# A change to a kernel

A Trainium2 kernel in raw Bass. Each change is traced through the code before it is run; then its result is given, and at the end why.

## The inputs

From the reference program:

~~~python
D_MODEL = 1024
BATCH = 1
SEQ = 512
DEPTH = 1
DEC_BATCH = 8
DEC_SEQ = 4
PAST_LEN = 4096
PAGE_SIZE = 128
HG_HEADS = 8
HG_DK = 128
HG_DV = 128
HG_WIDTH = HG_HEADS * HG_DK
HG_CHUNK = 64
SC_WIDTH = 1024
CONV_W = 3
N_GROUPS = 4
EXPERTS_PER_GROUP = 8
N_EXPERTS = N_GROUPS * EXPERTS_PER_GROUP
TOP_K = 2
D_EXPERT = 256
PLE_DIM = 256
EPS = 1e-6
IN_SIZES = (HG_WIDTH, HG_WIDTH, HG_WIDTH, HG_WIDTH, SC_WIDTH, SC_WIDTH, SC_WIDTH, D_MODEL, D_MODEL)
IN_COLS = 4 * HG_WIDTH + 3 * SC_WIDTH + 2 * D_MODEL
kernel_name = 'hgrn2_shortconv_hiermoe_ple_decode_step'
_drawn_inputs = setup_inputs
def setup_inputs(seed: int = 0) -> dict:
    key = jax.random.key(seed)
    ks = jax.random.split(key, 32)
    nrm = lambda k, shape, s=1.0: jax.random.normal(k, shape, jnp.float32) * s
    gain = lambda k, shape: 1.0 + 0.01 * jax.random.normal(k, shape, jnp.float32)
    return {
        'x_prompt': nrm(ks[0], (BATCH, SEQ, D_MODEL)),
        'x_sample': nrm(ks[1], (DEC_BATCH, DEC_SEQ, D_MODEL)),
        'state_hgrn': nrm(ks[2], (DEPTH, DEC_BATCH, HG_HEADS, HG_DK, HG_DV), 0.5),
        'state_conv': nrm(ks[3], (DEPTH, DEC_BATCH, CONV_W - 1, SC_WIDTH)),
        'p_prompt': nrm(ks[4], (DEPTH, BATCH, SEQ, PLE_DIM)),
        'p_sample': nrm(ks[5], (DEPTH, DEC_BATCH, DEC_SEQ, PLE_DIM)),
        'g_mix': gain(ks[6], (DEPTH, D_MODEL)),
        'w_in': nrm(ks[7], (DEPTH, D_MODEL, IN_COLS), D_MODEL ** -0.5),
        'hg_lower': nrm(ks[8], (DEPTH, HG_WIDTH)),
        'g_hg_out': gain(ks[9], (DEPTH, HG_WIDTH)),
        'w_br_a': nrm(ks[10], (DEPTH, HG_WIDTH, D_MODEL), HG_WIDTH ** -0.5),
        'w_conv': nrm(ks[11], (DEPTH, CONV_W, SC_WIDTH), CONV_W ** -0.5),
        'w_br_b': nrm(ks[12], (DEPTH, SC_WIDTH, D_MODEL), SC_WIDTH ** -0.5),
        'w_out': nrm(ks[13], (DEPTH, D_MODEL, D_MODEL), D_MODEL ** -0.5),
        'g_ffn': gain(ks[14], (DEPTH, D_MODEL)),
        'w_router_group': nrm(ks[15], (DEPTH, D_MODEL, N_GROUPS), D_MODEL ** -0.5),
        'b_router_group': nrm(ks[16], (DEPTH, N_GROUPS), 0.01),
        'w_router_expert': nrm(ks[17], (DEPTH, D_MODEL, N_EXPERTS), D_MODEL ** -0.5),
        'b_router_expert': nrm(ks[18], (DEPTH, N_EXPERTS), 0.01),
        'w_gate': nrm(ks[19], (DEPTH, N_EXPERTS, D_MODEL, D_EXPERT), D_MODEL ** -0.5),
        'w_up': nrm(ks[20], (DEPTH, N_EXPERTS, D_MODEL, D_EXPERT), D_MODEL ** -0.5),
        'w_down': nrm(ks[21], (DEPTH, N_EXPERTS, D_EXPERT, D_MODEL), D_EXPERT ** -0.5),
        'g_ple': gain(ks[22], (DEPTH, D_MODEL)),
        'w_ple_gate': nrm(ks[23], (DEPTH, D_MODEL, D_MODEL), D_MODEL ** -0.5),
        'w_ple_proj': nrm(ks[24], (DEPTH, PLE_DIM, D_MODEL), PLE_DIM ** -0.5),
        'g_final': gain(ks[25], (D_MODEL,)),
    }
def setup_inputs(seed=0):
    import zlib
    import numpy as np
    out = dict(_drawn_inputs(seed))
    spreads = {}
    factors = {'g_hg_out': 21.247,
     'b_router_expert': 9.715,
     'g_ple': 64.0,
     'g_final': 31.052,
     'g_ffn': 5.115,
     'b_router_group': 8.0}
    for name, (base, spread) in spreads.items():
        noise = np.random.default_rng([zlib.crc32(name.encode()), seed]).standard_normal(out[name].shape)
        drawn = base * np.exp(spread * noise) if base else spread * noise
        out[name] = __import__('jax').numpy.asarray(drawn.astype(out[name].dtype))
    for name, factor in factors.items():
        out[name] = (out[name] * factor).astype(out[name].dtype)
    return out
~~~

## The kernel

This version passes the check below. Parts that the changes do not touch are left out, as marked.

~~~python
from contextlib import ExitStack
import numpy as np
import concourse.bass as bass
from concourse import mybir
F32 = mybir.dt.float32
I32 = mybir.dt.int32
U32 = mybir.dt.uint32
U8 = mybir.dt.uint8
ALU = mybir.AluOpType
ACT = mybir.ActivationFunctionType
AX = mybir.AxisListType
P = 128
D = 1024
KT = D // P
TP = 512
NB, TB = 8, 4
TS = NB * TB
T = TP + TS
HF = T // 2
TOK = [128, 128, 128, 128, TS]
NT = len(TOK)
NH, DK = 8, 128
GH = 4
NC = TP // P
LEV = 7
NE, NG, EG = 32, 4, 8
DE = 256
PLE = 256
EPS = 1e-6
CAP = 128
RANKS = 640
FAR = 1 << 20
UW = 2 + TP + NB * (TB + 2)
COL = dict(q=0, fg=1024, v=2048, og=3072, cb=4096, cc=5120, ch=6144, ga=7168, gb=8192)
MIX = [("hT", KT * T), ("X", GH * T), ("cum", GH * T), ("Q", GH * T), ("V", NT * 512), ("Kl", GH * T),
       ("Ql", GH * HF), ("A", GH * T), ("qc", GH * T), ("ktT", 5 * 512), ("U", GH * UW), ("C", KT * T),
       ("oT", KT * T), ("m", KT * T), ("S", GH * P), ("S0", 2 * NB * P), ("Vb", NB * P), ("tmp", 2 * T)]
def schedule():
    ev = [("xT", t) for t in range(NT)]
    def tiles(kind, g):
        return [(kind, j) for j in (range(NT) if kind == "v" else range(4 * g, 4 * g + 4))]
    def front(g):
        return [*tiles("fg", g), ("gates", g), *tiles("q", g), ("qprep", g),
                *[("v", (g, t)) for t in range(NT)]]
    def attention(g):
        steps = [[("kT", g), ("lev", (g, 0))]]
        for l in range(LEV):
            steps.append([("sc", (g, l))] + ([("lev", (g, l + 1))] if l + 1 < LEV else []))
        steps.append([("diag", g)])
        for h in range(4 * g, 4 * g + 4):
            steps += [[("stA", h)], [("stB", h)]]
        return steps
    def weave(steps, fill):
        out, n = [], 0
        for i, s in enumerate(steps):
            out += s
            upto = (i + 1) * len(fill) // len(steps)
            out += fill[n:upto]
            n = upto
        return out
    ev += front(0)
    ev += weave(attention(0), [x for g in range(2) for k in ("cc", "ch", "cb") for x in tiles(k, g)])
    ev += [("cvout", 0)]
    ev += front(1)
    ev += weave(attention(1), [("stat", j) for j in range(4)] + tiles("og", 0) + tiles("gb", 0) + tiles("yb", 0)
                + tiles("gb", 1) + tiles("yb", 1))
    ev += [("stat", j) for j in range(4, 8)] + tiles("og", 1)
    for g in range(2):
        ev += tiles("ga", g)
        for i, e in enumerate(tiles("ya", g)):
            ev += [e] + ([("pT", t) for t in range(NT) if t % 4 == i] if g == 0 else [])
    return ev + [("pp", 0), ("pp", 1)]
TILE_KINDS = {"xT", "fg", "q", "v", "cc", "ch", "cb", "stat", "og", "gb", "yb", "ga", "ya"}
class Count:
    def __init__(self, by=1):
        self.n, self.by = 0, by
    def next(self):
        self.n += self.by
        return self.n
def layer(nc, a, o):
    ev = schedule()
    chunks, chunk_of, last_tile = [], {}, {}
    tile_no, n = {}, 0
    for kind, x in ev:
        if kind not in TILE_KINDS:
            continue
        tile_no[kind, x] = n
        if kind not in ("xT", "stat"):
            g = x[0] if kind == "v" else x // 4
            if kind in ("yb", "ya"):
                key = (kind, g, a["w_br_b" if kind == "yb" else "w_br_a"][0][:, 512 * g:512 * g + 512])
            else:
                key = (kind, g, a["w_in"][0][:, COL[kind] + 512 * g:COL[kind] + 512 * g + 512])
            if not chunks or chunks[-1][:2] != key[:2]:
# ... lines 95 to 105 left out
    def use(key, b):
        bank_use[key] = (b, used[b])
        used[b] += 1
    for kind, x in ev:
# ... lines 110 to 127 left out
    with ExitStack() as ctx:
        def sb(name, shape, dt=F32):
            return ctx.enter_context(nc.sbuf_tensor(name, shape, dt))
        def sem(name):
            return ctx.enter_context(nc.semaphore(name))
        W = sb("weights", [P, 2, KT, 512])
        arena = sb("arena", [P, sum(s for _, s in MIX)])
        R, at = {}, 0
        for name, size in MIX:
            R[name] = arena[:, at:at + size]
            R[name + "@"] = at
            at += size
        def area(off, size):
            return arena[:, off:off + size]
        hT = R["hT"].rearrange("p (k t) -> p k t", k=KT)
        X, cum, Q, A, qc, Kl = (R[k].rearrange("p (h t) -> p h t", h=GH) for k in ("X", "cum", "Q", "A", "qc", "Kl"))
        Ql = R["Ql"].rearrange("p (h t) -> p h t", h=GH)
        V = R["V"].rearrange("p (n d) -> p n d", n=NT)
        ktT = R["ktT"][:, 0:2048].rearrange("p (h c d) -> p h c d", h=GH, c=NC)
        ktTs = R["ktT"][:, 2048:2560].rearrange("p (h d) -> p h d", h=GH)
        U = R["U"].rearrange("p (j t) -> p j t", j=GH)
        SG = R["U"][:, 0:GH * T].rearrange("p (j t) -> p j t", j=GH)
        C, oT, m = (R[k].rearrange("p (k t) -> p k t", k=KT) for k in ("C", "oT", "m"))
        S = R["S"].rearrange("p (c d) -> p c d", c=NC)
        S0 = R["S0"].rearrange("p (s b d) -> p s b d", s=2, b=NB)
        Vb = R["Vb"].rearrange("p (b d) -> p b d", b=NB)
        tmp = R["tmp"].rearrange("p (s t) -> p s t", s=2)
        xt = area(R["C@"], NT * D).rearrange("p (n d) -> p n d", n=NT)
        cs = area(R["m@"], D)
        tab0 = area(R["m@"] + D, NE * RANKS * 4 // P).bitcast(I32)
        ident = sb("ident", [P, P])
        ones = sb("ones", [P, P])
        lmask = sb("level_masks", [P, LEV, 256], U8)
        smask = sb("sample_masks", [TS, 2, 16], U8)
        small = sb("small_consts", [P, 64])
        bmask, iota, tokno = small[:, 0:8], small[:, 8:40], small[:, 40:45]
        keep = sb("scan_keep", [P, TS])
        lmask_f = area(R["m@"] + 2 * D + P, LEV * 256)
        smask_f = area(R["m@"] + 2 * D + P + LEV * 256, 32)[0:TS]
        rows = area(R["m@"] + 2 * D, P)[0:48, :]
        gain = sb("gain_cols", [P, 48])
        cst = sb("conv_hist", [P, KT, 16])
        ul = sb("conv_tail", [P, KT, 18])
# ... lines 171 to 173 left out
        El = sb("exp_last", [P, GH, NC + NB])
        eps = sb("eps", [P, 2])
        tails = area(R["tmp@"], D)
        ew = [area(i * 6144, 6144) for i in range(2)]
        wgu = [e[:, 0:4096].rearrange("p (k n) -> p k n", k=KT) for e in ew]
# ... lines 179 to 204 left out
        pT = area(R["C@"] + NT * PLE, 2 * T).rearrange("p (k t) -> p k t", k=2)
# ... lines 206 to 215 left out
        M = area(at, NT * NE).rearrange("p (t e) -> p t e", t=NT)
# ... lines 217 to 238 left out
        ps = ctx.enter_context(nc.psum_tensor("ps", [P, 8, 512], F32))
        h2_dram = nc.dram_tensor("h2_rows", [T, D], F32).ap()
        y_dram = nc.dram_tensor("expert_rows", [2 * T, D], F32).ap()
        tab_dram = nc.dram_tensor("route_table", [NE * RANKS, 4], I32).ap()
# ... lines 243 to 253 left out
        d2p = sem("dve_to_pe")
# ... lines 255 to 266 left out
        tails_ready, tails_out = sem("tails_ready"), sem("tails_out")
        def waits_tile(eng, kind, x):
            n = tile_no[kind, x]
            eng.wait_ge(tile_ready[n % 2], n // 2 + 1)
            return 2 * (n % 2), tile_freed[n % 2]
        def after_tile(eng, kind, x):
            n = tile_no[kind, x]
            eng.wait_ge(tile_freed[n % 2], n // 2 + 1)
        def full(eng, key):
            b, i = bank_use[key]
            eng.wait_ge(bank_ready[b], i + 1)
            return b, bank_freed[b]
        def after_banks(eng, keys):
            last = {}
            for key in keys:
                b, i = bank_use[key]
                last[b] = i + 1
            for b, i in last.items():
                eng.wait_ge(bank_freed[b], i)
        def rsqrt(v, link, x, y, u):
            link(v.tensor_scalar(y.bitcast(I32), x.bitcast(I32), -0.5, float(0x5F3759DF), ALU.mult, ALU.add))
            for _ in range(3):
                link(v.tensor_tensor(u, y, y, ALU.mult))
                link(v.tensor_tensor(u, u, x, ALU.mult))
                link(v.tensor_scalar(u, u, -0.5, 1.5, ALU.mult, ALU.add))
                link(v.tensor_tensor(y, y, u, ALU.mult))
        def rstd(v, link, sums, r):
            link(v.tensor_scalar(sums, sums, 1.0 / D, EPS, ALU.mult, ALU.add))
            rsqrt(v, link, sums, r, nw[0:r.shape[0], 0:r.shape[1]])
        def halves(b):
            return ps[:, b:b + 2, 0:HF]
        def split(x):
            return x.rearrange("p (s t) -> p s t", s=2)
        def tok(t):
            return slice(t * P, t * P + TOK[t])
        def lvl(x, l, heads=True):
            hs = 64 >> l
            if hs <= 2:
                return x.rearrange("p h (b two i) -> p (h b) two i", two=2, i=hs)
            return x[:, :, 0:TP].rearrange("p h (b two i) -> p h b two i", two=2, i=hs)
        def lvq(l):
            hs = 64 >> l
            if hs <= 2:
                return Ql.rearrange("p h (b i) -> p (h b) i", i=hs)
            return Ql[:, :, 0:256].rearrange("p h (b i) -> p h b i", i=hs)
        def ple_proj(pe, t, b):
            for k in range(2):
                for c in range(2):
                    ins = nc.tensor.matmul(ps[0:TOK[t], b + c, :], pT[:, k, tok(t)], wpp[:, k, 512 * c:512 * c + 512],
                                           start=(k == 0), stop=(k == 1))
            ins.then_inc(pp_ready, 1)
        with nc.Block() as block:
# ... lines 319 to 329 left out
                def load_chunk():
                    c = n_chunk[0]
                    n_chunk[0] += 1
                    if c >= 2:
                        last = last_tile[c - 2]
                        sp.wait_ge(tile_ready[last % 2], last // 2 + 1)
                    sp.dma_start(W[:, c % 2], chunks[c][2].rearrange("(k p) n -> p k n", p=P)).then_inc(w_loaded[c % 2], 16)
# ... lines 337 to 401 left out
            def _(act):
                step, d2a_n = Count(), Count()
                def link(ins):
                    ins.then_inc(act_step, 1)
                    act.wait_ge(act_step, step.next())
                def from_dve():
                    act.wait_ge(d2a, d2a_n.next())
                from_dve()
                for kind, x in ev:
# ... lines 411 to 415 left out
                    elif kind == "fg":
                        b, freed = waits_tile(act, kind, x)
                        if x >= 4:
                            for h in range(GH):
                                full(act, ("diag", 0, h))
                            full(act, ("diags", 0))
                        nc.scalar.activation(split(X[:, x % 4, :]), halves(b), ACT.Copy).then_inc(freed, 1)
                    elif kind in ("q", "og"):
                        b, freed = waits_tile(act, kind, x)
                        from_dve()
                        nc.scalar.activation(split(tmp[:, x % 2, :]), halves(b), ACT.Tanh, scale=0.5).then_inc(a2d, 1)
                    elif kind == "v":
                        b, freed = waits_tile(act, kind, x)
                        g, t = x
                        if g:
# ... lines 431 to 433 left out
                    elif kind == "gates":
                        from_dve()
                        link(nc.scalar.activation(qc, qc, ACT.Exp))
                        nc.scalar.activation(Kl, qc, ACT.Ln, bias=eps[:, 1:2]).then_inc(a2d, 1)
                        from_dve()
                        nc.scalar.activation(X, X, ACT.Exp).then_inc(a2d, 1)
                    elif kind == "qprep":
                        from_dve()
                        nc.scalar.activation(qc, cum, ACT.Exp).then_inc(a2d, 1)
                        nc.scalar.activation(El[:, :, 0:NC], cum[:, :, P - 1:TP:P], ACT.Exp).then_inc(a2d, 1)
                        nc.scalar.activation(El[:, :, NC:NC + NB], cum[:, :, TP + TB - 1:T:TB], ACT.Exp).then_inc(a2d, 1)
                        from_dve()
                        nc.scalar.activation(Kl, Kl, ACT.Exp).then_inc(a2d, 1)
# ... lines 447 to 454 left out
                    elif kind == "lev":
# ... lines 456 to 460 left out
                        k = lvl(Kl, l)
                        k = k[:, :, 0, :] if len(k.shape) == 4 else k[:, :, :, 0, :]
                        nc.scalar.activation(k, k, ACT.Exp).then_inc(a2d, 1)
                    elif kind == "stB":
                        b, freed = full(act, ("o", x))
                        nc.scalar.activation(oT[:, x, 0:TP], ps[:, b, :], ACT.Copy).then_inc(freed, 1)
                        b, freed = full(act, ("os", x))
                        nc.scalar.activation(oT[:, x, TP:T], ps[:, b, 0:TS], ACT.Copy).then_inc(freed, 1)
                    elif kind == "cc":
                        b, freed = waits_tile(act, kind, x)
                        nc.scalar.activation(split(C[:, x, :]), halves(b), ACT.Copy).then_inc(freed, 1)
                    elif kind == "ch":
                        j = x % 4
                        u = U[:, j, :]
                        from_dve()
                        nc.scalar.activation(u[:, 2:2 + TP], C[:, x, 0:TP], ACT.Copy).then_inc(a2d, 1)
                        us = u[:, 2 + TP:UW].rearrange("p (b t) -> p b t", b=NB)
                        nc.scalar.activation(us[:, :, 2:2 + TB], C[:, x, TP:T].rearrange("p (b t) -> p b t", b=NB),
                                             ACT.Copy).then_inc(a2d, 1)
                        nc.scalar.activation(us[:, :, 0:2], cst[:, x, :].rearrange("p (b t) -> p b t", b=NB),
                                             ACT.Copy).then_inc(a2d, 1)
                        nc.scalar.activation(ul[:, x, 0:2], C[:, x, TP - 2:TP], ACT.Copy).then_inc(a2d, 1)
                        nc.scalar.activation(ul[:, x, 2:18].rearrange("p (b t) -> p b t", b=NB),
                                             C[:, x, TP:T].rearrange("p (b t) -> p b t", b=NB)[:, :, 2:4],
                                             ACT.Copy).then_inc(a2d, 1)
                    elif kind == "stat":
                        if x % 2:
                            from_dve()
                            for j in (x - 1, x):
                                b, freed = waits_tile(act, kind, j)
                                link(nc.scalar.activation(split(tmp[:, j % 2, :]), halves(b), ACT.Ln, bias=eps[:, 0:1],
                                                          scale=1.0 / P))
                            for j in (x - 1, x):
                                nc.scalar.activation(tmp[:, j % 2, :], tmp[:, j % 2, :], ACT.Exp, scale=-0.5).then_inc(a2d, 1)
                    elif kind in ("gb", "ga"):
                        b, freed = waits_tile(act, kind, x)
                        from_dve()
                        nc.scalar.activation(split(SG[:, x % 4, :]), halves(b), ACT.Tanh, scale=0.5).then_inc(freed, 1)
                    elif kind == "pT":
                        act.wait_ge(pt_ready, x + 1)
                        nc.scalar.activation(pT[:, :, tok(x)], ps[:, 4 + x % 4, 0:2 * P].rearrange("p (k t) -> p k t", k=2)[:, :, 0:TOK[x]],
                                             ACT.Copy).then_inc(pt_copied, 1)
            @block.vector
            def _(dve):
                v = nc.vector
                step, a2d_n = Count(), Count()
                def link(ins):
                    ins.then_inc(dve_step, 1)
                    dve.wait_ge(dve_step, step.next())
                def from_act():
                    dve.wait_ge(a2d, a2d_n.next())
                def sigmoid(x):
                    return v.tensor_scalar(x, x, 0.5, 0.5, ALU.mult, ALU.add)
                link(v.memset(ss[:, :], 0.0))
                link(v.memset(eps[:, 0:1], EPS))
                link(v.memset(eps[:, 1:2], 1.0))
                link(v.memset(keep[:, :], 1.0))
                link(v.memset(keep[:, 0:TS:TB], 0.0))
                v.memset(ones[:, :], 1.0).then_inc(d2a, 1)
                dve.wait_ge(d2a, 1)
                dve.wait_ge(pool_set, 1)
                dve.wait_ge(id_loaded, 16)
                def scaled(t):
                    n = TOK[t]
                    v.tensor_scalar(xt[0:n, t, :], xt[0:n, t, :], rs[0:n, t:t + 1], None, ALU.mult).then_inc(d2p, 1)
                for kind, x in ev:
                    if kind == "xT":
# ... lines 528 to 536 left out
                        if x == 0:
                            dve.wait_ge(rows_ready, 1)
                            v.tensor_copy(gain[:, :], ps[:, 4, 0:48]).then_inc(rows_freed, 1)
                            dve.wait_ge(rows_ready, 2)
                            v.tensor_copy(cst[:, :, :], ps[:, 5, 0:128].rearrange("p (k c) -> p k c", k=KT)).then_inc(rows_freed, 1)
                            dve.wait_ge(rows_freed, 2)
                        b, freed = waits_tile(dve, kind, x)
                        v.tensor_tensor(hT[:, :, tok(x)],
                                        ps[:, b:b + 2, :].rearrange("p s (k t) -> p (s k) t", k=4)[:, :, 0:n],
                                        gain[:, 0:8].unsqueeze(2).to_broadcast([P, 8, n]), ALU.mult).then_inc(freed, 1)
                    elif kind == "gates":
                        if x == 0:
# ... lines 549 to 570 left out
                    elif kind in ("q", "og"):
                        b, freed = waits_tile(dve, kind, x)
                        v.engine_nop().then_inc(d2a, 1)
                        from_act()
                        link(sigmoid(tmp[:, x % 2, :]))
                        if kind == "q":
                            v.tensor_tensor(split(Q[:, x % 4, :]), split(tmp[:, x % 2, :]), halves(b), ALU.mult).then_inc(freed, 1)
                            after_tile(dve, kind, x)
                        else:
                            link(v.tensor_tensor(split(tmp[:, x % 2, :]), split(tmp[:, x % 2, :]), halves(b), ALU.mult))
                            v.tensor_tensor(oT[:, x, :], oT[:, x, :], tmp[:, x % 2, :], ALU.mult).then_inc(freed, 1)
                            after_tile(dve, kind, x)
                    elif kind == "qprep":
# ... lines 584 to 676 left out
                    elif kind == "ch":
                        b, freed = waits_tile(dve, kind, x)
                        after_tile(dve, "cc", x)
                        j = x % 4
                        u = U[:, j, :]
                        us = u[:, 2 + TP:UW].rearrange("p (b t) -> p b t", b=NB)
                        v.tensor_tensor(split(C[:, x, :]), split(C[:, x, :]), halves(b), ALU.mult).then_inc(freed, 1)
                        after_tile(dve, kind, x)
                        link(v.memset(u[:, 0:2], 0.0))
                        v.engine_nop().then_inc(d2a, 1)
# ... lines 687 to 689 left out
                        cvs = C[:, x, TP:T].rearrange("p (b t) -> p b t", b=NB)
                        w = [gain[:, 24 + 8 * i + x:25 + 8 * i + x] for i in range(3)]
                        link(v.tensor_scalar(cv, u[:, 0:TP], w[0], None, ALU.mult))
                        link(v.tensor_scalar(cvs, us[:, :, 0:TB], w[0], None, ALU.mult))
                        for i in (1, 2):
                            link(v.scalar_tensor_tensor(cv, u[:, i:i + TP], w[i], cv, ALU.mult, ALU.add))
                            link(v.scalar_tensor_tensor(cvs, us[:, :, i:i + TB], w[i], cvs, ALU.mult, ALU.add))
                    elif kind == "cb":
                        b, freed = waits_tile(dve, kind, x)
                        v.tensor_tensor(split(C[:, x, :]), split(C[:, x, :]), halves(b), ALU.mult).then_inc(freed, 1)
                    elif kind == "cvout":
                        after_tile(dve, "cb", 6), after_tile(dve, "cb", 7)
                        v.engine_nop().then_inc(d2p, 1)
                        dve.wait_ge(rows_ready, 3)
                        link(v.tensor_copy(tails[0:18, 0:512], ps[0:18, 6, :]))
                        v.tensor_copy(tails[0:18, 512:1024], ps[0:18, 7, :]).then_inc(tails_ready, 1)
                        dve.wait_ge(tails_ready, 1)
                        dve.wait_ge(tails_out, 32)
                    elif kind == "stat":
                        b5, b7 = bank_use["o", x], bank_use["os", x]
                        dve.wait_ge(bank_freed[5], b5[1] + 1), dve.wait_ge(bank_freed[7], b7[1] + 1)
                        if x % 4 >= 2:
                            after_tile(dve, "stat", x - 2)
                        v.tensor_tensor(SG[:, x % 2, :], oT[:, x, :], oT[:, x, :], ALU.mult).then_inc(d2p, 1)
                        if x % 2:
                            v.engine_nop().then_inc(d2a, 1)
                        for j in (x - 1, x) if x % 2 else ():
                            b, freed = waits_tile(dve, kind, j)
                            from_act()
                            v.scalar_tensor_tensor(oT[:, j, :], oT[:, j, :], gain[:, 8 + j:9 + j], tmp[:, j % 2, :],
                                                   ALU.mult, ALU.mult).then_inc(freed, 1)
                            after_tile(dve, kind, j)
                    elif kind in ("gb", "ga"):
                        v.engine_nop().then_inc(d2a, 1)
                        after_tile(dve, kind, x)
                        link(sigmoid(SG[:, x % 4, :]))
                    elif kind == "yb":
                        b, freed = waits_tile(dve, kind, x)
                        v.tensor_tensor(split(m[:, x, :]), split(SG[:, x % 4, :]), halves(b), ALU.mult).then_inc(freed, 1)
                        after_tile(dve, kind, x)
                    elif kind == "ya":
                        b, freed = waits_tile(dve, kind, x)
                        link(v.tensor_tensor(split(SG[:, x % 4, :]), split(SG[:, x % 4, :]), halves(b), ALU.mult))
                        v.tensor_tensor(m[:, x, :], m[:, x, :], SG[:, x % 4, :], ALU.add).then_inc(freed, 1)
                        after_tile(dve, kind, x)
            @block.tensor
            def _(pe):
                mm, tr = nc.tensor.matmul, nc.tensor.transpose
                d2p_n = Count()
                def from_dve():
                    pe.wait_ge(d2p, d2p_n.next())
                def empty(key):
                    b, i = bank_use[key]
                    if i:
                        pe.wait_ge(bank_freed[b], i)
                    return b
# ... lines 746 to 753 left out
                for kind, x in ev:
# ... lines 755 to 775 left out
                                after_tile(pe, "og", j)
# ... lines 777 to 828 left out
                    elif kind == "stA":
# ... lines 830 to 835 left out
                        for c in range(NC):
                            ins = mm(ps[:, b, c * P:c * P + P], ktT[:, h, c, :], V[:, c, h * P:h * P + P], start=True, stop=True)
                        ins.then_inc(bank_ready[b], 1)
                    elif kind == "stB":
# ... lines 840 to 846 left out
                        for c in range(NC):
                            cc = slice(c * P, c * P + P)
                            ins = mm(ps[:, b, cc], V[:, c, hv], A[:, h, cc], start=True, stop=(c == 0))
                            if c:
                                ins = mm(ps[:, b, cc], S[:, c - 1, :], qc[:, h, cc], start=False, stop=True)
                        ins.then_inc(bank_ready[b], 1)
                        b = empty(("os", x))
                        pe.wait_ge(s0_loaded[s], 16 * (x // 2 + 1))
                        mm(ps[:, b, 0:TS], V[0:TS, 4, hv], A[0:TS, h, TP:T], start=True, stop=False)
                        for r in range(NB):
                            ins = mm(ps[:, b, r * TB:r * TB + TB], S0[:, s, r, :], qc[:, h, TP + r * TB:TP + r * TB + TB],
                                     start=False, stop=(r == NB - 1))
                        ins.then_inc(bank_ready[b], 1)
                        for i in range(2):
                            b = empty(("si", x, i))
                            mm(ps[:, b, :], ktTs[0:TS, h, :], Vb[0:TS, 4 * i:4 * i + 4, :].rearrange("p b d -> p (b d)"),
                               start=True, stop=True).then_inc(bank_ready[b], 1)
                    elif kind == "stat":
                        from_dve()
                        for s in range(2):
                            ins = mm(ps[:, b + s, 0:HF], ones[:, :], SG[:, x % 2, s * HF:s * HF + HF], start=True, stop=True)
                        ins.then_inc(tile_ready[n % 2], 1)
                    elif kind == "pT":
                        r, b = TOK[x], 4 + x % 4
                        if x == 0:
                            pe.wait_ge(p_loaded, 48)
                            after_banks(pe, [("inc", 7), ("o", 7), ("os", 7), ("si", 7, 0), ("si", 7, 1)])
                        if x == 4:
                            pe.wait_ge(pt_copied, 1)
                        for k in range(2):
                            ins = tr(ps[:, b, k * P:k * P + r], pt[0:r, x, k * P:k * P + P], ident[0:r, 0:r])
                        ins.then_inc(pt_ready, 1)
                    elif kind == "pp":
                        pe.wait_ge(pt_copied, NT)
                        ple_proj(pe, x, 4 + 2 * x)
                    elif kind == "cvout":
                        from_dve()
                        after_banks(pe, [("si", 3, 0), ("os", 3)])
                        for k in range(KT):
# ... lines 886 to 896 left out
        def load_expert(sp, e, s):
            gate = a["w_gate"][0][bass.ds(e, 1)].rearrange("e (k p) n -> p (e k) n", p=P)
            up = a["w_up"][0][bass.ds(e, 1)].rearrange("e (k p) n -> p (e k) n", p=P)
            sp.dma_start(wgu[s][:, :, 0:DE], gate).then_inc(gu_loaded[s], 16)
            sp.dma_start(wgu[s][:, :, DE:2 * DE], up).then_inc(gu_loaded[s], 16)
        def load_down(sp, e, s):
            down = a["w_down"][0][bass.ds(e, 1)].rearrange("e (k p) n -> p (e k) n", p=P)
            sp.dma_start(wdn[s][:, :, :], down).then_inc(dn_loaded[s], 16)
        with nc.Block() as block:
# ... lines 906 to 939 left out
            def _(pe):
                mm, tr = nc.tensor.matmul, nc.tensor.transpose
                c0, c1 = wo_chunk, wo_chunk + 1
                def project(t, cols):
                    n, b = TOK[t], 2 * (t % 2)
                    if t >= 2:
                        pe.wait_ge(x1_ready, t - 1)
                    for k in range(KT):
                        for s in cols:
                            ins = mm(ps[0:n, b + s, :], m[:, k, tok(t)], W[:, (c0 + s) % 2, k, :], start=(k == 0), stop=(k == KT - 1))
                    if 1 in cols:
                        ins.then_inc(wo_ready, 1)
# ... lines 952 to 974 left out
                for t in range(NT):
# ... lines 976 to 987 left out
                    for u in range(t):
                        mm(ps[0:n, 7, 0:NE], ones[:, 0:n], M[:, u, :], start=(u == 0), stop=False)
                    mm(ps[0:n, 7, 0:NE], tri[0:n, 0:n], M[0:n, t, :], start=(t == 0), stop=True).then_inc(rank_ready, 1)
                for u in range(NT):
                    ins = mm(ps[:, 5, 0:NE], ones[0:TOK[u], :], M[0:TOK[u], u, :], start=(u == 0), stop=(u == NT - 1))
# ... lines 993 to 996 left out
            def _(act):
                step = Count()
                def link(ins):
                    ins.then_inc(step2["act"], 1)
                    act.wait_ge(step2["act"], step.next())
                def norm(t):
                    n = TOK[t]
                    act.wait_ge(x1_ready, t + 1)
                    if t >= 2:
                        act.wait_ge(h2_out[t % 2], 16 * (t // 2))
                        act.wait_ge(h2t_ready, t - 1)
                    nc.scalar.activation(h2[t % 2][0:n, :], x1[0:n, t, :], ACT.Square, accum_out=ss[0:n, t:t + 1]).then_inc(r_ready, 1)
                def turned(t):
                    n = TOK[t]
                    act.wait_ge(h2t_ready, t + 1)
                    if t:
                        act.wait_ge(lg_ready, t)
                    nc.scalar.activation(h2T[:, :, 0:n], ps[:, 4:6, :].rearrange("p s (k t) -> p (s k) t", k=4)[:, :, 0:n],
                                         ACT.Copy).then_inc(h2t_copied, 1)
                def keep_ple(t, b):
                    act.wait_ge(pp_ready, t + 1)
                    nc.scalar.activation(ppr[t][0:TOK[t], :].rearrange("p (s d) -> p s d", s=2), ps[0:TOK[t], b:b + 2, :],
                                         ACT.Copy).then_inc(pp_copied, 1)
# ... lines 1020 to 1024 left out
                for t in range(NT):
                    n = TOK[t]
                    act.wait_ge(exp_asked, t + 1)
                    link(nc.scalar.activation(expj[0:n, :], lg[0:n, 0:4], ACT.Exp, bias=rf[0:n, 2:3], accum_out=rf[0:n, 0:1]))
                    nc.scalar.activation(rf[0:n, 1:2], top[0:n, 1, 1:2], ACT.Exp, bias=rf[0:n, 3:4]).then_inc(exp_done, 1)
                    if t + 1 < NT:
                        turned(t + 1)
# ... lines 1032 to 1038 left out
            def _(dve):
                v = nc.vector
                step = Count()
                def link(ins):
                    ins.then_inc(step2["dve"], 1)
                    dve.wait_ge(step2["dve"], step.next())
# ... lines 1045 to 1048 left out
                def residual(t):
                    n, b = TOK[t], 2 * (t % 2)
                    dve.wait_ge(wo_ready, t + 1)
                    y = x1[0:n, t, :].rearrange("p (s d) -> p s d", s=2)
                    v.tensor_tensor(y, y, ps[0:n, b:b + 2, :], ALU.add).then_inc(x1_ready, 1)
                def scaled(t):
                    n = TOK[t]
                    dve.wait_ge(r_ready, t + 1)
                    rstd(v, link, ss[0:n, t:t + 1], rs[0:n, t:t + 1])
                    v.scalar_tensor_tensor(h2[t % 2][0:n, :], x1[0:n, t, :], rs[0:n, t:t + 1], gffn[0:n, :], ALU.mult,
                                           ALU.mult).then_inc(h2_ready, 1)
                def choose(t):
                    n = TOK[t]
                    dve.wait_ge(lg_ready, t + 1)
                    L = lg[0:n, :]
# ... lines 1064 to 1118 left out
        with nc.Block() as block:
# ... lines 1120 to 1139 left out
                def gather(e, s, first=False):
                    if not first:
                        pool.wait_ge(t_ready, e - 1)
                    nc.gpsimd.tensor_copy(gidx[s], tb[:, bass.ds(e, 1), 0]).then_inc(g_idx, 1)
                    pool.wait_ge(g_idx, e + 1)
                    pool.reg_add(bound, zero, T - 1)
                    nc.gpsimd.indirect_dma_start(out=xg[s], out_offset=None, in_=h2_dram,
                                                 in_offset=bass.IndirectOffsetOnAxis(ap=gidx[s], axis=0),
                                                 bounds_check=bound, oob_is_err=False).then_inc(gathered[s], 16)
                def scatter(e, s):
                    pool.wait_ge(yo_a, e + 1)
                    pool.wait_ge(yo_v, e + 1)
                    nc.gpsimd.tensor_copy(sidx[s], tb[:, bass.ds(e, 1), 1]).then_inc(s_idx, 1)
                    pool.wait_ge(s_idx, e + 1)
                    pool.reg_add(bound, zero, 2 * T - 1)
                    nc.gpsimd.indirect_dma_start(out=y_dram, out_offset=bass.IndirectOffsetOnAxis(ap=sidx[s], axis=0),
                                                 in_=yo[s], in_offset=None,
                                                 bounds_check=bound, oob_is_err=False).then_inc(y_out[s], 16)
# ... lines 1158 to 1169 left out
            def wait_for(eng, sem, value):
                if not isinstance(value, int) or value > 0:
                    eng.wait_ge(sem, value)
            def phases(eng, prologue, body):
                prologue()
                for s in range(2):
                    body(s, s, True, True)
                with eng.Fori(1, NE // 2 - 1) as i:
                    for s in range(2):
                        body(2 * i + s, s, True, True)
                body(NE - 2, 0, True, False)
                body(NE - 1, 1, False, False)
# ... lines 1182 to 1184 left out
                def turn(e, s, n):
                    pe.wait_ge(gathered[s], n)
                    wait_for(pe, t_cp_a, e)
                    wait_for(pe, t_cp_v, e)
                    for k in range(KT):
                        ins = tr(ps[:, k // 4, (k % 4) * P:(k % 4) * P + P], xg[s][:, k * P:k * P + P], ident[:, :])
                    ins.then_inc(t_ready, 1)
                def gate_up(e, s, n):
                    pe.wait_ge(gu_loaded[s], n)
                    pe.wait_ge(t_cp_a, e + 1)
                    pe.wait_ge(t_cp_v, e + 1)
                    wait_for(pe, hid_ready, e - 1)
                    for k in range(KT):
                        ins = mm(ps[:, 2 + s, :], xgT[s][:, k, :], wgu[s][:, k, :], start=(k == 0), stop=(k == KT - 1))
                    ins.then_inc(gu_ready, 1)
# ... lines 1200 to 1220 left out
                def prologue():
                    turn(0, 0, 16)
                    turn(1, 1, 16)
                    gate_up(0, 0, 32)
                phases(pe, prologue, body)
            @block.scalar
            def _(act):
                def copy_t(e, s):
                    act.wait_ge(t_ready, e + 1)
                    wait_for(act, gu_ready, e - 1)
                    nc.scalar.activation(xgT[s][:, 0:4, :], ps[:, 0, :].rearrange("p (k t) -> p k t", k=4),
                                         ACT.Copy).then_inc(t_cp_a, 1)
                def gate(e, s):
                    act.wait_ge(gu_ready, e + 1)
                    wait_for(act, hid_ready, e - 1)
                    nc.scalar.activation(sg[s], ps[:, 2 + s, 0:DE], ACT.Tanh, scale=0.5).then_inc(tanh_done, 1)
                def rows_out(e, s, n):
                    act.wait_ge(dn_ready, e + 1)
                    wait_for(act, y_out[s], n)
                    nc.scalar.activation(yo[s][:, 0:512], ps[:, 4, :], ACT.Copy).then_inc(yo_a, 1)
                def body(e, s, more, more2):
                    if more:
                        gate(e + 1, 1 - s)
                    if more2:
                        copy_t(e + 2, s)
                    rows_out(e, s, 8 * (e - s))
                def prologue():
                    copy_t(0, 0)
                    copy_t(1, 1)
                    gate(0, 0)
# ... lines 1251 to 1254 left out
                def copy_t(e, s):
                    dve.wait_ge(t_ready, e + 1)
                    wait_for(dve, gu_ready, e - 1)
                    v.tensor_copy(xgT[s][:, 4:8, :], ps[:, 1, :].rearrange("p (k t) -> p k t", k=4)).then_inc(t_cp_v, 1)
                def gate(e, s):
                    dve.wait_ge(tanh_done, e + 1)
                    v.tensor_scalar(sg[s], sg[s], 0.5, 0.5, ALU.mult, ALU.add).then_inc(vstep, 1)
                    dve.wait_ge(vstep, 2 * e + 1)
                    v.tensor_tensor(sg[s], sg[s], ps[:, 2 + s, 0:DE], ALU.mult).then_inc(vstep, 1)
                    dve.wait_ge(vstep, 2 * e + 2)
                    wait_for(dve, ht_ready, e - 1)
                    v.scalar_tensor_tensor(hid[s], sg[s], tb[:, bass.ds(e, 1), 2].bitcast(F32),
                                           ps[:, 2 + s, DE:2 * DE], ALU.mult, ALU.mult).then_inc(hid_ready, 1)
                def rows_out(e, s, n):
                    dve.wait_ge(dn_ready, e + 1)
                    wait_for(dve, y_out[s], n)
                    v.tensor_copy(yo[s][:, 512:1024], ps[:, 5, :]).then_inc(yo_v, 1)
                def body(e, s, more, more2):
                    dve.wait_ge(ht_ready, e + 1)
                    wait_for(dve, dn_ready, e - 1)
                    v.tensor_copy(hidT[s], ps[:, 6, 0:DE].rearrange("p (k t) -> p k t", k=2)).then_inc(ht_copied, 1)
                    if more:
                        gate(e + 1, 1 - s)
                    if more2:
                        copy_t(e + 2, s)
                    rows_out(e, s, 8 * (e - s))
                def prologue():
                    copy_t(0, 0)
                    copy_t(1, 1)
                    gate(0, 0)
# ... lines 1285 to 1289 left out
        BLOCKS = (T - CAP + P - 1) // P
        with nc.If(over > 0):
            with nc.Block() as block:
                @block.sync
                def _(sp):
                    def blocks(e):
                        for b in range(BLOCKS):
                            if not (isinstance(e, int) and b == 0):
                                sp.wait_ge(f_y, 16 * BLOCKS * e + 16 * b)
                            if b == 0:
                                one = bass.ds(e, 1)
                                sp.dma_start(wgu[0][:, :, 0:DE], a["w_gate"][0][one].rearrange("e (k p) n -> p (e k) n", p=P)).then_inc(f_w, 16)
                                sp.dma_start(wgu[0][:, :, DE:2 * DE], a["w_up"][0][one].rearrange("e (k p) n -> p (e k) n", p=P)).then_inc(f_w, 16)
                                sp.dma_start(wdn[0], a["w_down"][0][one].rearrange("e (k p) n -> p (e k) n", p=P)).then_inc(f_w, 16)
                                sp.wait_ge(f_w, 48 * e + 48)
                            sp.dma_start(ftab, tab_dram[bass.ds(RANKS * e + P * b + CAP, P), :]).then_inc(f_tab, 16)
# ... lines 1306 to 1346 left out
                def _(act):
                    with act.Fori(0, NE * BLOCKS) as j:
                        act.wait_ge(f_gu, j + 1)
                        nc.scalar.activation(sg[0], ps[:, 2, 0:DE], ACT.Tanh, scale=0.5).then_inc(f_tanh, 1)
                @block.vector
                def _(dve):
# ... lines 1353 to 1374 left out
        with nc.Block() as block:
            @block.sync
            def _(sp):
                for t in range(NT):
                    for k in range(2):
                        r0 = k * T + t * P
                        sp.dma_start(yk[t][k][0:TOK[t], :], y_dram[r0:r0 + TOK[t], :]).then_inc(y_in[t], 16)
                for t in range(NT):
                    n = TOK[t]
                    sp.wait_ge(out_ready, t + 1)
                    dst = o["y_prompt"][0, t * P:t * P + P, :] if t < 4 else o["y_sample"].rearrange("b t d -> (b t) d")
                    sp.dma_start(dst, out3[t % 2][0:n, :]).then_inc(y_stored[t % 2], 16)
                sp.wait_ge(y_stored[0], 16 * 3)
                sp.wait_ge(y_stored[1], 16 * 2)
# ... lines 1389 to 1391 left out
                def turn(t):
                    n = TOK[t]
                    pe.wait_ge(h3_ready, t + 1)
                    if t:
                        pe.wait_ge(h3t_copied, t)
                    for k in range(KT):
                        ins = tr(ps[:, k // 4, (k % 4) * P:(k % 4) * P + n], h3[t % 2][0:n, k * P:k * P + P], ident[0:n, 0:n])
                    ins.then_inc(h3t_ready, 1)
# ... lines 1400 to 1414 left out
            def _(act):
                def rms(t, done):
                    n = TOK[t]
                    nc.scalar.activation(squares[0:n, :], x1[0:n, t, :], ACT.Square, accum_out=ss[0:n, t:t + 1]).then_inc(done, 1)
                    act.wait_ge(done, t + 1)
                def norm2(t):
                    act.wait_ge(x2_ready, t + 1)
                    rms(t, r3_ready)
                norm2(0)
                norm2(1)
                for t in range(NT):
# ... lines 1426 to 1431 left out
                    nc.scalar.activation(s3[t % 2][0:n, :].rearrange("p (s d) -> p s d", s=2), ps[0:n, b:b + 2, :], ACT.Tanh,
                                         scale=0.5).then_inc(tanh3, 1)
                    act.wait_ge(x3_ready, t + 1)
                    rms(t, r4_ready)
            @block.vector
            def _(dve):
                v = nc.vector
                step = Count()
                def link(ins):
                    ins.then_inc(step3["dve"], 1)
                    dve.wait_ge(step3["dve"], step.next())
                def experts_in(t):
                    n, x = TOK[t], x1[0:TOK[t], t, :]
                    dve.wait_ge(y_in[t], 32)
                    link(v.tensor_tensor(x, x, yk[t][0][0:n, :], ALU.add))
                    v.tensor_tensor(x, x, yk[t][1][0:n, :], ALU.add).then_inc(x2_ready, 1)
                    dve.wait_ge(r3_ready, t + 1)
                    if t >= 2:
                        dve.wait_ge(h3t_ready, t - 1)
                    rstd(v, link, ss[0:n, t:t + 1], rs[0:n, t:t + 1])
                    v.tensor_scalar(h3[t % 2][0:n, :], x, rs[0:n, t:t + 1], None, ALU.mult).then_inc(h3_ready, 1)
                def turned(t):
                    n = TOK[t]
                    dve.wait_ge(h3t_ready, t + 1)
                    if t >= 2:
                        dve.wait_ge(pg_ready, t - 1)
                    v.tensor_tensor(h3T[t % 2][:, :, 0:n], ps[:, 0:2, :].rearrange("p s (k t) -> p (s k) t", k=4)[:, :, 0:n],
                                    gain[:, 16:24].unsqueeze(2).to_broadcast([P, 8, n]), ALU.mult).then_inc(h3t_copied, 1)
                experts_in(0)
                turned(0)
# ... lines 1462 to 1478 left out
_INS = ['x_prompt', 'x_sample', 'state_hgrn', 'state_conv', 'p_prompt', 'p_sample', 'g_mix', 'w_in', 'hg_lower',
# ... lines 1480 to 1482 left out
_OUTS = [("y_prompt", (1, TP, D)), ("y_sample", (NB, TB, D)), ("hgrn_prompt", (1, 1, NH, DK, DK)),
         ("conv_prompt", (1, 1, 2, D)), ("hgrn_sample", (1, NB, NH, DK, DK)), ("conv_sample", (1, NB, 2, D))]
def constants():
# ... lines 1486 to 1488 left out
    for l in range(LEV):
# ... lines 1490 to 1492 left out
        lmask[:, l] = np.tile(late, (1, NC))
# ... lines 1494 to 1501 left out
def kernel(**inputs):
# ... lines 1503 to 1505 left out
    arrays, ins, outs = {}, {}, {}
# ... lines 1507 to 1510 left out
    for name, x in arrays.items():
        ins[name[3:]] = nc.dram_tensor(name, x.shape, mybir.dt.from_np(x.dtype), kind="ExternalInput").ap()
    for name, shape in _OUTS:
        outs[name] = nc.dram_tensor(f"out_{name}", shape, F32, kind="ExternalOutput").ap()
# ... lines 1515 to 1518 left out
~~~

## The check

Each version is built for the chip and then run in the instruction-level simulator with its race detector on. The run must end, and the outputs must be finite and agree with the reference within bounds. A version can fail by a data race, a semaphore race, a deadlock, NaN or inf, wrong values, a read of memory that it has not written, or a refusal by the build. The simulator fills memory that was never written with NaN and refuses most reads of bytes that still belong to an earlier tile.

## Change 1, to the kernel above

~~~diff
--- before.py
+++ after.py
@@ -62,13 +62,11 @@
     ev += weave(attention(0), [x for g in range(2) for k in ("cc", "ch", "cb") for x in tiles(k, g)])
     ev += [("cvout", 0)]
     ev += front(1)
-    ev += weave(attention(1), [("stat", j) for j in range(4)] + tiles("og", 0) + tiles("gb", 0) + tiles("yb", 0)
-                + tiles("gb", 1) + tiles("yb", 1))
-    ev += [("stat", j) for j in range(4, 8)] + tiles("og", 1)
-    for g in range(2):
-        ev += tiles("ga", g)
-        for i, e in enumerate(tiles("ya", g)):
-            ev += [e] + ([("pT", t) for t in range(NT) if t % 4 == i] if g == 0 else [])
+    ev += weave(attention(1), tiles("gb", 0) + tiles("yb", 0) + tiles("gb", 1) + tiles("yb", 1)
+                + [("stat", j) for j in range(4)] + tiles("og", 0))
+    ev += weave([[e] for e in tiles("ga", 0)], [("stat", j) for j in range(4, 8)]) + tiles("og", 1)
+    ev += [("pT", t) for t in range(NT)]
+    ev += tiles("ya", 0) + tiles("ga", 1) + tiles("ya", 1)
     return ev + [("pp", 0), ("pp", 1)]
 TILE_KINDS = {"xT", "fg", "q", "v", "cc", "ch", "cb", "stat", "og", "gb", "yb", "ga", "ya"}
 class Count:
@@ -146,6 +144,7 @@
         ktT = R["ktT"][:, 0:2048].rearrange("p (h c d) -> p h c d", h=GH, c=NC)
         ktTs = R["ktT"][:, 2048:2560].rearrange("p (h d) -> p h d", h=GH)
         U = R["U"].rearrange("p (j t) -> p j t", j=GH)
+        squares1 = R["cum"].rearrange("p (j t) -> p j t", j=GH)
         SG = R["U"][:, 0:GH * T].rearrange("p (j t) -> p j t", j=GH)
         C, oT, m = (R[k].rearrange("p (k t) -> p k t", k=KT) for k in ("C", "oT", "m"))
         S = R["S"].rearrange("p (c d) -> p c d", c=NC)
@@ -710,7 +709,8 @@
                         dve.wait_ge(bank_freed[5], b5[1] + 1), dve.wait_ge(bank_freed[7], b7[1] + 1)
                         if x % 4 >= 2:
                             after_tile(dve, "stat", x - 2)
-                        v.tensor_tensor(SG[:, x % 2, :], oT[:, x, :], oT[:, x, :], ALU.mult).then_inc(d2p, 1)
+                        sq = SG if x < 4 else squares1
+                        v.tensor_tensor(sq[:, x % 2, :], oT[:, x, :], oT[:, x, :], ALU.mult).then_inc(d2p, 1)
                         if x % 2:
                             v.engine_nop().then_inc(d2a, 1)
                         for j in (x - 1, x) if x % 2 else ():
@@ -864,7 +864,7 @@
                     elif kind == "stat":
                         from_dve()
                         for s in range(2):
-                            ins = mm(ps[:, b + s, 0:HF], ones[:, :], SG[:, x % 2, s * HF:s * HF + HF], start=True, stop=True)
+                            ins = mm(ps[:, b + s, 0:HF], ones[:, :], (SG if x < 4 else squares1)[:, x % 2, s * HF:s * HF + HF], start=True, stop=True)
                         ins.then_inc(tile_ready[n % 2], 1)
                     elif kind == "pT":
                         r, b = TOK[x], 4 + x % 4
~~~

### Trace

1. Hunks, in order.
 - Schedule: the fill of `weave(attention(1), ...)` becomes gb 0-3, yb 0-3, gb 4-7, yb 4-7, stat 0-3, og 0-3. After it comes `weave([[e] for e in tiles("ga", 0)], stat 4..7)`, then og 4-7, all five pT, ya 0-3, ga 4-7, ya 4-7. This alters tile numbers, the order of weight chunks, the PSUM pairs 0-1 and 2-3, and `tile_ready`/`tile_freed`.
 - `squares1`: a new [P, 4, T] view over `R["cum"]`.
 - DVE stat: squares of tiles 4-7 go to `squares1[:, x % 2, :]` instead of `SG`.
 - PE stat: the matmul reads the same choice of buffer.

2. Expansion of the new weave. `steps` has 4 entries and `fill` has 4, so `upto = (i + 1) * 4 // 4` is 1, 2, 3, 4. The list is ga 0, stat 4, ga 1, stat 5, ga 2, stat 6, ga 3, stat 7. Each `out += s` adds one tuple, so the events are well formed.

3. Weight chunks. `if kind not in ("xT", "stat")` keeps stat out of the chunk list, so the interleaved stats do not split the ga chunk: ga 0-3 keep one key. The chunks after the front are gb0, yb0, gb1, yb1, og0, ga0, og1, ya0, ga1, ya1: ten, where the old order also had ten. The parity that the second block takes from `wo_chunk` does not move on this account. `load_chunk` waits for `last_tile[c - 2]`, a number formed from the same schedule.

4. Tile numbers. xT takes 0-4. Front 0 has 4 + 4 + 5 = 13 tiles, 5-17. The 24 conv tiles take 18-41. Front 1 takes 42-54. Then gb 0-3 are 55-58, yb 0-3 are 59-62, gb 4-7 are 63-66, yb 4-7 are 67-70, stat 0-3 are 71-74, og 0-3 are 75-78. After that ga 0 is 79, stat 4 is 80, ga 1 is 81, stat 5 is 82. The attention events are not in `TILE_KINDS`, so they take no numbers. `waits_tile` returns `2 * (n % 2)`: even tiles lie in banks 0-1, odd tiles in banks 2-3.

5. Is the early gb safe in `SG`, which overlays `U`? DVE's convolution reads of `U` end before DVE reaches gb, with `link` on each of them, and ACT writes `SG` only after `from_dve()`, which the DVE `engine_nop` at gb meets. The matmuls for yb read `C`, complete after cvout. This closes.

6. Are the squares of stat 0-3 in `SG[:, 0:2]` safe after yb? yb 4 and 5 read `SG[:, 0]` and `SG[:, 1]` on DVE, and each ends in `after_tile(dve, kind, x)`. Stat 0 follows on DVE, so the overwrite is ordered. ga 0 then writes `SG[:, 0]` on ACT after its d2a increment, which DVE issues after stat 3 has waited for tiles 73 and 74. Those waits cover the PE's reads of the squares. This closes.

7. Who uses `cum` when stat 4 writes it? The printed ACT readers are in qprep, which precedes the attention, and each of them increments a2d. Stat 4 lies after the whole of attention(1). Some DVE uses are in left-out lines, but those are earlier in DVE's queue than its work at stat 3, and the `after_tile` waits at stat 3 cover them. T columns per slot fit GH * T. The square is a VectorE write of fp32 in SBUF and a TensorE moving read of 272 columns, both legal. d2p orders the write before the matmul.

8. Now the pair of stats with a ga tile between. Stat 4 is tile 80 and stat 5 is tile 82: both even, both in banks 0-1. In the old order stat 4 and 5 were consecutive, hence in different pairs. Who frees tile 80? Only the DVE line `v.scalar_tensor_tensor(oT[:, j, :], ...).then_inc(freed, 1)`, under `for j in (x - 1, x) if x % 2 else ()`. So tile 80 is freed while DVE processes stat 5, and not at stat 4.

9. What does DVE need for that? At stat 5 it issues the square (d2p), then the `engine_nop` (d2a), then for j = 4 it waits for `tile_ready[0] >= 41`, which stat 4's matmul meets. Then comes `from_act()`. The a2d increment it awaits is from the ACT stat branch: `nc.scalar.activation(tmp[:, j % 2, :], ..., ACT.Exp, scale=-0.5).then_inc(a2d, 1)`.

10. What does ACT need for that Exp? It sits in a second loop, after the loop `for j in (x - 1, x): b, freed = waits_tile(act, kind, j)` with the two Ln's. The trip j = 5 waits for `tile_ready[82 % 2] >= 82 // 2 + 1`, that is `tile_ready[0] >= 42`. So no Exp runs until stat 5's matmul has completed. Could an earlier spare a2d increment release DVE instead? The Count pairs them: ACT does nothing at even stat, ga gives no a2d, and earlier ones are consumed by q, og and the others. None is spare.

11. What does PE need for stat 5? It writes banks 0-1, which tile 80 still occupies. The PE tile prologue is in left-out lines, but `tile_freed` exists to guard reuse of a pair: tile 82 needs the even tiles 0 to 80 freed, 41 increments, and `tile_freed[0]` stands at 40. For most tiles the printed lines hold no other order between a tile's consumers and the PE's write two tiles later, so the passing code must have that wait.

12. The ring: PE awaits the freeing of tile 80; DVE frees it after ACT's Exp for j = 4; ACT issues that Exp after the Ln of tile 82; tile 82 is ready after PE's matmul. Does the ga tile between break it? ga 1 (tile 81) uses the other pair and is freed by ACT's Tanh, which is complete before stat 5; it frees nothing in `tile_freed[0]`. The Trainium skill states that the engines have their own instruction streams and meet only through semaphores, so no other agent adds the missing increment. The ring closes on every schedule.

13. Stat 0-3 in the new place are tiles 71-74: the pairs (71, 72) and (73, 74) have opposite parities, so the same code does not stall there. Stat 6 and 7 (tiles 84 and 86) would stall likewise, if reached.

14. The rest: pT 4 follows pT 0 into bank 4 with `pe.wait_ge(pt_copied, 1)`, and ya 0-3 read `SG` written by ga 0-3, which og does not touch. Neither adds an earlier fault.

15. Forecast: the rename of the squares buffer is clean, but the alternation with ga puts both halves of each stat pair into one PSUM pair, while ACT wants both ready before either is freed. The run should stop at stat 5 with PE, ACT and DVE waiting on each other. A race on banks 0-1 would be the outcome only if the unseen prologue lacked its wait, which the passing code makes implausible.

Verdict before the run: it deadlocks (chance of passing: 3 in 100).

### Result

The version deadlocked.

~~~text
DeadlockException: Deadlock detected!
simulate(): machine quiescent with 10 timeline(s) still parked — deadlock:
  Core 0: PE waits for ACT, ACT waits for PE.
  The program has branches, so an instruction said to be still to come may never run.
  Core 0: PE is stuck at I-3893 (EventSemaphore, just before kernel.py:867): tile_freed0 (Sem102) is 40 and must be >= 41. ACT I-648 (Activation, kernel.py:497) would add 1, but comes 32 instructions after I-602, where ACT is stuck; 11 more instructions would add to it.
  Core 0: ACT is stuck at I-602 (Activation, kernel.py:490): tile_ready0 (Sem100) is 41 and must be >= 42. PE I-3895 (Matmult, kernel.py:867) would add 1, but comes 2 instructions after I-3893, where PE is stuck; 10 more instructions would add to it.
  Core 0: PL is stuck at I-4276 (EventSemaphore, just before kernel.py:928): barrier_Pool_Activation_PE_DVE_SP_gather (Sem96) is 0 and must be >= 4. SP I-4273 (Drain, just before kernel.py:900) would add 1, but comes 6 instructions after I-171, where SP is stuck; 19 more instructions would add to it.
  Core 0: SP is stuck at I-171 (DMACopy, kernel.py:335): tile_ready1 (Sem10
~~~

## Trying a fix

Step 12 found it: PE's line 867 sees `tile_freed0` 40, needs 41; ACT's line 490 sees `tile_ready0` 41, needs 42. The cut SP entry and PL's barrier wait are separate. Stat partners need adjacent tile numbers, so the new `weave` must alternate pairs.

~~~diff
--- before.py
+++ after.py
@@ -65,5 +65,5 @@
     ev += weave(attention(1), tiles("gb", 0) + tiles("yb", 0) + tiles("gb", 1) + tiles("yb", 1)
                 + [("stat", j) for j in range(4)] + tiles("og", 0))
-    ev += weave([[e] for e in tiles("ga", 0)], [("stat", j) for j in range(4, 8)]) + tiles("og", 1)
+    ev += weave([tiles("ga", 0)[i:i + 2] for i in (0, 2)], [("stat", j) for j in range(4, 8)]) + tiles("og", 1)
     ev += [("pT", t) for t in range(NT)]
     ev += tiles("ya", 0) + tiles("ga", 1) + tiles("ya", 1)
~~~

The order becomes ga 0, ga 1, stat 4, stat 5, ga 2, ga 3, stat 6, stat 7. Stats take tiles 81, 82, 85 and 86, so each couple uses both PSUM pairs and ACT can see both ready. Chunk count and d2a/a2d pairing stay. The remaining risk is hidden behind the stall: a left-out load may reuse `cum` after the attention, or the early pT may meet a late load. A pass is still more likely. Chance of passing: 77 in 100.

The patched version passed the check.

The run confirms that stats 4-7, as tiles 81, 82, 85 and 86, clear the stall, and that the rest passes; no chip run was made. It cures the fault and keeps `squares1`, giving up only the one-by-one alternation with ga. ACT's `stat` branch still relies on opposite parity. Adjacent numbers suffice. SP and PL are not "separate": SP waits on `tile_ready`, and PL awaits SP's Drain.

## Why change 1 failed

Two tiles that ACT needs ready together, before either is freed, must lie in different PSUM pairs while DVE's release of the first waits for an Exp behind both Ln's. The rule comes from the code. Before the change consecutive stats had opposite parities. A chip would hang too: the Trainium skill's page "Debugging Trainium Hangs" lists unsatisfiable semaphore waits as a cause.

The trace in hindsight. Steps 8 to 12 decided it, and they hold. Step 11 inferred PE's wait from left-out lines; the message's EventSemaphore on `tile_freed0` settles it. Step 7 placed DVE's earlier uses of `cum` ahead of the waits at stat 3 with lines unseen; the patched version keeps `squares1` and passes, which fits, though a simulator pass says nothing of the chip. Step 13's later stall at stats 6 and 7 (tiles 84 and 86) follows from the code but was not reached in the failing version's run.

To carry over. When a schedule is reordered over buffers chosen by tile-number parity, recompute the parity of tiles that one engine needs ready together before either is freed, and find which instruction frees each.
